# A change to a kernel

A Trainium2 kernel in raw Bass. Each change is traced through the code before it is run; then its result is given, and at the end why.

## The inputs

From the reference program:

~~~python
D_MODEL = 1024
BATCH = 1
SEQ = 512
DEPTH = 2
DEC_BATCH = 8
DEC_SEQ = 1
PAST_LEN = 2048
PAGE_SIZE = 128
D_SSM = D_MODEL // 2
SSM_GROUP = 16
N_GROUPS = D_SSM // SSM_GROUP
SSM_N = 64
N_HEADS = 8
HEAD_DIM = 64
D_ATT = N_HEADS * HEAD_DIM
IDX_HEADS = 8
IDX_DIM = 64
INDEX_TOPK = 256
Q_BLOCK = 32
IDX_SCALE = IDX_DIM ** -0.5 * IDX_HEADS ** -0.5
ATT_SCALE = HEAD_DIM ** -0.5
D_FF = 2816
EPS = 1e-6
IN_WIDTHS = (D_SSM, D_ATT, D_ATT, D_ATT, IDX_HEADS * IDX_DIM, IDX_DIM, IDX_HEADS, D_MODEL, D_MODEL)
IN_WIDTH = sum(IN_WIDTHS)
kernel_name = "hybrid_s5_dsa_macaron_decode_step"
_gather_rows = jax.vmap(lambda rows, ids: rows[ids])
~~~

The reference program's inputs, by name, type and shape:

~~~text
x_prompt: float32 [1, 512, 1024]
x_sample: float32 [8, 1, 1024]
cache_k: float32 [2, 160, 128, 8, 64]
cache_v: float32 [2, 160, 128, 8, 64]
cache_idx_k: float32 [2, 160, 128, 64]
state_ssm_re: float32 [2, 8, 32, 64]
state_ssm_im: float32 [2, 8, 32, 64]
page_table: int32 [8, 16]
c_prompt: float32 [1, 1024]
c_sample: float32 [8, 1024]
mod_w: float32 [2, 1024, 9216]
mod_b: float32 [2, 9216]
norm_pre: float32 [2, 3, 1024]
norm_post: float32 [2, 3, 1024]
ffn1_in: float32 [2, 1024, 5632]
ffn1_out: float32 [2, 2816, 1024]
w_in: float32 [2, 1024, 4680]
ssm_log_dt: float32 [2, 32]
ssm_a_re: float32 [2, 32, 64]
ssm_a_im: float32 [2, 32, 64]
ssm_b_re: float32 [2, 32, 64, 16]
ssm_b_im: float32 [2, 32, 64, 16]
ssm_c_re: float32 [2, 32, 16, 64]
ssm_c_im: float32 [2, 32, 16, 64]
ssm_d: float32 [2, 512]
glu_w: float32 [2, 512, 1024]
glu_v: float32 [2, 512, 1024]
w_branch_attn: float32 [2, 512, 1024]
w_out: float32 [2, 1024, 1024]
ffn2_in: float32 [2, 1024, 5632]
ffn2_out: float32 [2, 2816, 1024]
~~~

## The kernel

This version passes the check below. Parts that the changes do not touch are left out, as marked.

~~~python
import concourse.bass as bass
import concourse.mybir as mybir
import numpy as np
FP32 = mybir.dt.float32
FP32R = mybir.dt.float32r
BF16 = mybir.dt.bfloat16
I32 = mybir.dt.int32
ALU = mybir.AluOpType
ACT = mybir.ActivationFunctionType
AX = mybir.AxisListType
P = 128
EPS = 1e-6
BIG = 1e30
CAUSAL_FILL = -3.0e38
# ... lines 15 to 17 left out
        self.eng, self.sem, self.n, self.off = eng, sem, 0, None
# ... lines 19 to 24 left out
    def step(self, ins):
        self(ins)
        self.wait()
    def rolled(self, trips, per, body, first=0):
        n0 = self.n
        if trips - first > 1:
            with self.eng.Fori(first, trips - 1) as i:
                self.off = (i - first) * per if first else i * per
                body(i)
                assert self.n == n0 + per, (self.n - n0, per)
            self.off = None
            self.n = n0 + (trips - 1 - first) * per
        n1 = self.n
        body(trips - 1)
        assert self.n == n1 + per, (self.n - n1, per)
class Chunk:
    def __init__(self, base, shift, elems, in_place=False):
        self.slot, self.shift, self.elems, self.base, self.in_place = base % 4, shift, elems, base, in_place
    def number(self, plus=0):
        return self.base + plus if self.shift is None else self.shift + (self.base + plus)
# ... lines 45 to 47 left out
def build(nc, io, dims):
    (L, T, DEC, DM, DFF, DSSM, GC, NG, NS, H, HD, IH, IDX, PAST, PAGE, NPHYS, TOPK_P, TOPK_S) = dims
    KD = DM // P
    TOK = T + DEC
    HALF = TOK // 2
    TT = T // P
# ... lines 54 to 58 left out
    DA = H * HD
    HPAD = TOK
# ... lines 61 to 64 left out
    LC = 4
    BLK = 8 * P
# ... lines 67 to 72 left out
    phases, evicts_a, evicts_d = {}, {}, {}
    c = a = d = 0
    for name, chunks, elems, ea, ed in (
            ('mod', 4 * MOD_FIRST, BLK, MOD_FIRST, MOD_FIRST),
            ('f1i0', 4 * FH[0], BLK, FH[0], FH[0]), ('f1o0', 16, FH[0] // 2 * P, 8, 0),
# ... lines 78 to 90 stand in the diff
        return phases['qi'][0] <= base < phases['f2i0'][0]
    def chunk(name, j, i=0, stride=0):
        base = phases[name][0] + j
        if type(i) is int:
            base += i * stride
            return Chunk(base, None, sizes[base], in_place(base)) if base < CHUNKS else None
        return Chunk(base, i * stride, sizes[base], in_place(base))
    def sb(name, shape, dt=FP32):
        return nc.alloc_sbuf_tensor(name, shape, dt)
    x_at = (nc.sbuf_base + 31) // 32 * 32
    if x_at > nc.sbuf_base:
        nc.alloc_sbuf_tensor("align", [P, x_at - nc.sbuf_base], mybir.dt.uint8)
    xT = sb("xT", [P, KD, TOK])
    h_at = (nc.sbuf_base + 31) // 32 * 32
    h_hi = nc.alloc_sbuf_tensor("h_hi", [P, KD, HPAD], FP32R)
    l_at = (nc.sbuf_base + 31) // 32 * 32
    h_lo = nc.alloc_sbuf_tensor("h_lo", [P, KD, HPAD], FP32R)
# ... lines 108 to 113 left out
    ones = sb("ones", [P, P])
    sel18 = sb("sel18", [2 * NC, NC])
    samesample = sb("samesample", [P, P])
    before = sb("before", [P, P])
    pick_at = (nc.sbuf_base + 31) // 32 * 32
    pick = sb("pick", [DEC, DEC, P])
    spread = sb("spread", [DEC, P])
# ... lines 121 to 145 left out
    tmpn = nr("tmpn", [P, 2, TOK])
    hf = nr("hf", [P, 2, TOK])
    sq = nr("sq", [P, 2, TOK])
# ... lines 149 to 154 stand in the diff
    v_s = mr("v_s", [KIW, DA])
    qs_at = mr.at
    q_s = mr("q_s", [DEC, DA])
# ... lines 158 to 168 left out
    def over(name, shape, at, dt=FP32):
        return nc.alloc_sbuf_tensor_at(name, shape, dt, offset=at)
# ... lines 171 to 174 left out
    w_hi = over("w_hi", [P, 4, BLK], ring0 + 4 * BLK * 4, FP32R)
# ... lines 176 to 179 left out
    def lows(ch):
        return lo_over if ch.in_place else lo_apart
# ... lines 182 to 195 left out
    gT = mix("gT", [P, 2 * KD, TOK])
# ... lines 197 to 199 left out
    y_hi = over("y_hi", [P, KD // 2, TOK], u_at, FP32R)
# ... lines 201 to 203 left out
    y_lo = mix("y_lo", [P, KD // 2, TOK], FP32R)
# ... lines 205 to 229 left out
    qs = sq_("qs", [P, 2, DEC, IH])
    wdg = sq_("wdg", [DEC, DEC, IH])
# ... lines 232 to 235 left out
    mix.at = kk_at + LC * 2 * GC * 4 * 2
    knb = sk_("knb", [NS, P])
# ... lines 238 to 246 left out
    S = mix("S", [P, PAGE + 1])
# ... lines 248 to 272 left out
    cg = tail("cg", [P, 4])
    gi = tail("gi", [P, 2 * DEC], I32)
    vb = tail("vb", [P, 2, 2 * DEC])
    nsel8 = tail("nsel8", [P, DEC])
    assert tail.at <= ca_at
    tail.at = ca_at
# ... lines 279 to 282 left out
    eq = tail("eq", [P, PAGE + 1])
    gt = over("gt", [P, PAGE + 1], fin_at)
    sl = over("sl", [P, PAGE + 1], counting_at)
# ... lines 286 to 288 left out
    mx_hi = mx("mx_hi", [P, KD, TOK], FP32R)
    mx_lo = mx("mx_lo", [P, KD, TOK], FP32R)
    ar = Region(x_at, x_at + KD * TOK * 4)
    bias_at = ar.at
    bias = ar("bias", [P, TT, T])
    score_at = ar.at
# ... lines 295 to 301 left out
    ex = over("ex", [P, 2, T], lg_at + 2 * T * 4)
    K_BUFS = 3
# ... lines 304 to 310 stand in the diff
    ay = Region(qi_at, ylo_at)
    Lg = ay("Lg", [P, DEC, 2, H])
# ... lines 313 to 315 left out
    of_sample = ay("of_sample", [DEC * H, DEC])
    dg64 = ay("dg64", [DEC * H, DEC * H])
# ... lines 318 to 323 stand in the diff
    PS = nc.alloc_psum_tensor("PS", [P, 4, 2, 512])
    sems = {}
    def sem(name):
        if name not in sems:
            sems[name] = nc.alloc_semaphore(name)
        return sems[name]
# ... lines 330 to 412 left out
    hi_done, lo_done, chunk_used = sem("hi_done"), sem("lo_done"), sem("chunk_used")
    ev_a, ev_d = sem("ev_a"), sem("ev_d")
    act_own, dve_own = sem("act_own"), sem("dve_own")
    vec_in, vec_turned, vec_ready = sem("vec_in"), sem("vec_turned"), sem("vec_ready")
# ... lines 417 to 424 stand in the diff
                            'w_branch_attn', 'w_out')}
    kout_sent = [sem(f"kout_sent{q}") for q in range(2)]
# ... lines 427 to 455 stand in the diff
    w_turned, nk_used = sem("w_turned"), sem("nk_used")
    mod_added, exd_zeroed, heads_masked, att_s_done = (sem(n) for n in ("mod_added", "exd_zeroed", "heads_masked", "att_s_done"))
# ... lines 458 to 466 left out
    def trips(eng, n, body):
        with eng.Fori(0, n - 1) as i:
            body(i)
        body(n - 1)
    def layer(l):
        lds = bass.ds(l, 1)
        def rows_of(name, k0, nk, col, width):
            return W[name][lds, k0 * P if type(k0) is int else 0:(k0 + nk) * P if type(k0) is int else nk * P,
                           bass.ds(col, width)].rearrange("a (k p) n -> p (a k) n", p=P)
# ... lines 476 to 478 left out
        with nc.Block() as block:
            @block.sync
            def _(sp):
                def load(ch, parts):
                    if in_place(ch.base - 4 if ch.shift is None else ch.base):
                        sp.wait_ge(chunk_used, ch.number(-3))
                    elif ch.shift is not None or ch.base >= 4:
                        sp.wait_ge(lo_done, ch.number(-3))
                    dst = stage[:, ch.slot, 0:ch.elems]
                    sp.dma_start(dst.rearrange("p (k n) -> p k n", k=parts.shape[1]), parts)\
                        .then_inc(stage_full[ch.slot], 16)
# ... lines 490 to 544 left out
                with sp.Fori(0, 2) as i:
# ... lines 546 to 553 stand in the diff
                out('ssm_im_prompt', finT[GP:2 * GP, :], lambda v: v.rearrange(flat).rearrange("(c p) -> c p", p=P), states_sent)
                sp.wait_ge(states_out, 2)
# ... lines 556 to 566 left out
                sp.wait_ge(rows_out, 1)
# ... lines 568 to 586 stand in the diff
            @block.scalar
            def _(act):
                own = Chain(act, act_own)
                def split(ch):
                    if ch is None:
                        return
                    act.wait_ge(stage_full[ch.slot], ch.arrivals())
                    if ch.shift is not None or ch.base >= 4:
                        act.wait_ge(chunk_used, ch.number(-3))
                    nc.scalar.activation(w_hi[:, ch.slot, 0:ch.elems], stage[:, ch.slot, 0:ch.elems], ACT.Copy)\
                        .then_inc(hi_done, 1)
                def std(n):
                    act.wait_ge(sumT_ready, n + 1)
                    own(nc.scalar.activation(stdT[:, 0:TT], PS[:, 3, 1, 16:16 + TT], ACT.Sqrt, bias=eps[:], scale=1.0 / DM))
                    nc.scalar.activation(stdT[0:DEC, TT:TT + 1], PS[0:DEC, 3, 1, 16 + TT:17 + TT], ACT.Sqrt,
                                         bias=eps[0:DEC, :], scale=1.0 / DM).then_inc(std_ready, 1)
# ... lines 603 to 607 left out
                def modulate(j):
                    for k in range(KD):
                        n = j * KD + k
                        act.wait_ge(xn_ready, n + 1)
# ... lines 612 to 619 stand in the diff
# ... lines 620 to 697 left out
                def copy_pair(dst, u, func=ACT.Copy, sem_=ev_a):
                    nc.scalar.activation(dst, PS[:, u, :, 0:HALF], func).then_inc(sem_, 1)
# ... lines 700 to 709 stand in the diff
                    act.wait_ge(c_turned2, 2)
                    for r, scale in enumerate((1.0, -1.0)):
                        nc.scalar.activation(C0[:, r].rearrange("p a b -> p (a b)"), PS[:, 2, r, :], ACT.Copy, scale=scale)\
                            .then_inc(ct_ready, 1)
# ... lines 714 to 720 stand in the diff
                        outputs_turned()
                    act.wait_ge(chunk_used, chunk('qi', u).number(1))
# ... lines 723 to 790 left out
                for u in range(8):
                    split(chunk('qk', u + 2))
                    act.wait_ge(chunk_used, chunk('qk', u).number(1))
                    copy_pair(halves((qT if u < 4 else kT)[:, u % 4:u % 4 + 1, :]), (u + 1) % 2)
# ... lines 795 to 802 stand in the diff
                    nc.scalar.activation(vP[:, t, :], PS[:, 1 + t // 2, t % 2, :], ACT.Copy).then_inc(ev_a, 1)
                nc.scalar.activation(v_s[0:DEC, :], PS[64:KIW, 3, 0, :], ACT.Copy).then_inc(ev_a, 1)
# ... lines 805 to 834 left out
                def exps(n):
# ... lines 836 to 839 left out
                    nc.scalar.activation(ex[:, n % 2, 0:nk], lg[:, n % 2, 0:nk], ACT.Exp, bias=att1[:, 1, n:n + 1],
                                         accum_out=att1[:, 2, n:n + 1]).then_inc(ex_ready, 1)
# ... lines 842 to 847 left out
                def attended(t):
# ... lines 849 to 882 stand in the diff
# ... lines 883 to 896 left out
            def _(pe):
                def mm(out, lhsT, rhs, start=True, stop=True):
                    return nc.tensor.matmul(out, lhsT, rhs, start=start, stop=stop)
# ... lines 900 to 935 left out
                def tile(pair, chunks, rhs, first=0, h_waits=None, between={}, before_rest=None):
                    x_hi, x_lo = rhs
                    total = sum(n for _, _, n, _ in chunks)
                    for ch, k0, n, M in chunks:
                        if k0 and before_rest is not None:
                            before_rest()
                        pe.wait_ge(lo_done, ch.number(1))
                        for k in range(n):
                            if h_waits is not None:
                                pe.wait_ge(h_lo_ready, h_waits + k0 + k + 1)
                            for w, x in ((w_hi, x_hi), (w_hi, x_lo), (lows(ch), x_hi)):
                                for half in range(2):
                                    last = mm(PS[0:M, pair, half, 0:HALF], w[:, ch.slot, k * M:(k + 1) * M],
                                              x[:, first + k0 + k, half * HALF:(half + 1) * HALF],
                                              start=(k0 + k == 0 and w is w_hi and x is x_hi),
                                              stop=(k0 + k == total - 1 and w is not w_hi))
                            if k == n - 1:
                                last.then_inc(chunk_used, 1)
                            if k in between:
                                between[k]()
                def evicted(phase):
                    pe.wait_ge(ev_a, evicts_a[phase])
                    if evicts_d[phase]:
                        pe.wait_ge(ev_d, evicts_d[phase])
# ... lines 960 to 1022 left out
                def parameters_turned():
# ... lines 1024 to 1036 stand in the diff
                            last = turn(PS[:, 2, r, t * P:(t + 1) * P], cx[:, r, t, :], P)
# ... lines 1038 to 1041 left out
                for u in range(4):
                    if u == 0:
# ... lines 1044 to 1050 stand in the diff
                         between={3: outputs_turned} if u == 1 else {})
# ... lines 1052 to 1069 left out
                def new_weights():
                    pe.wait_ge(ev_a, evicts_a['ki'] + 1)
# ... lines 1072 to 1079 stand in the diff
                    pe.wait_ge(pages_in, l * 16 + 16)
# ... lines 1081 to 1182 left out
                for j in range(4):
                    ch = chunk('v', j)
                    pe.wait_ge(lo_done, ch.number(1))
                    for t in range(TT + 1):
                        cols = slice(t * P, (t + 1) * P) if t < TT else slice(TOK - KIW, TOK)
                        out = PS[0:KIW, 3, 0, :] if t == TT else PS[:, 1 + t // 2, t % 2, :]
                        for k in range(2):
                            for w, x in ((w_hi, h_hi), (w_hi, h_lo), (lows(ch), h_hi)):
                                last = mm(out, x[:, 2 * j + k, cols], w[:, ch.slot, k * DA:(k + 1) * DA],
# ... lines 1192 to 1198 stand in the diff
                    last.then_inc(turned, 1)
# ... lines 1200 to 1204 left out
                    last = turn(PS[:, 3, 0, t * KIW:(t + 1) * KIW], kiT[0:KIW, t * P:(t + 1) * P], KIW)
# ... lines 1206 to 1217 stand in the diff
                    for s in range(PAGE // 4):
                        slot = q * (PAGE // 4) + s
# ... lines 1220 to 1251 left out
                def values(n):
# ... lines 1253 to 1256 left out
                    for b in range(t + 1):
# ... lines 1258 to 1270 stand in the diff
                    if n + 2 < len(units_):
                        logits(n + 2)
# ... lines 1273 to 1282 stand in the diff
                turn(PS[0:DEC * H, 1, 1, 0:P], b64[:, 0, :], P).then_inc(mx_turned, 1)
# ... lines 1284 to 1297 left out
                for f in range(4):
# ... lines 1299 to 1311 stand in the diff
                    for u in range(4):
                        pe.wait_ge(ev_a, i * 4 + (evicts_a['wo'] + u - 3))
                        tile(u, [(chunk('wo', u, i, 4), 0, KD, P)], (mx_hi, mx_lo))
# ... lines 1315 to 1320 left out
            def _(dve):
                own = Chain(dve, dve_own)
                def split(ch):
                    if ch is None:
                        return
                    dve.wait_ge(hi_done, ch.number(1))
                    nc.vector.tensor_tensor(lows(ch)[:, ch.slot, 0:ch.elems], stage[:, ch.slot, 0:ch.elems],
                                            w_hi[:, ch.slot, 0:ch.elems].bitcast(FP32), ALU.subtract).then_inc(lo_done, 1)
# ... lines 1329 to 1468 left out
                def V(i):
                    return sm[:, i, :]
# ... lines 1471 to 1479 left out
                def samples_operands():
# ... lines 1481 to 1490 left out
                    own(nc.vector.tensor_copy(knb[:].rearrange("p (b g) -> p b g", g=NPG),
                                              kiT[0:IDX, T:TOK].unsqueeze(2).to_broadcast([IDX, DEC, NPG])))
# ... lines 1493 to 1501 stand in the diff
                    ts(new2[:, 1:2], lastpage[:], -1.0, 3.0e38, ALU.add, ALU.mult)
# ... lines 1503 to 1536 left out
                def outputs_blocked():
                    dve.wait_ge(ssm_in, SSM_IN)
                    for r in range(2):
                        for q in range(2):
                            i = nc.vector.tensor_scalar(cx[:, r, :, q * NS:(q + 1) * NS], craw[:, r], parity[:, q:q + 1], None, ALU.mult)
                            if q == 0:
# ... lines 1543 to 1553 stand in the diff
                    ts(smi[:], V(4), float(1 / (2 * np.pi)), None, ALU.mult)
# ... lines 1555 to 1561 stand in the diff
                    ts(V(11), V(11), -2.0, 1.0, ALU.mult, ALU.add)
# ... lines 1563 to 1770 left out
                for u in range(8):
# ... lines 1772 to 1777 left out
# ... lines 1778 to 1784 stand in the diff
                own(nc.vector.tensor_copy(q_s[:], PS[0:DEC, 2, 1, :]))
# ... lines 1786 to 1791 left out
                for q in kout_sent:
# ... lines 1793 to 1812 stand in the diff
# ... lines 1813 to 1847 left out
                own.step(nc.vector.reduce_sum(nl[:], prn[:].rearrange("p (h d) -> p h d", d=HD), AX.X))
# ... lines 1849 to 1856 stand in the diff
# ... lines 1857 to 1873 left out
                def attended(t):
# ... lines 1875 to 1890 stand in the diff
                own(nc.vector.reduce_sum(of_sample[:], square.rearrange("p (b h) -> p b h", h=H), AX.X))
# ... lines 1892 to 1923 left out
                nc.vector.tensor_tensor(own_head[:].rearrange("p (h d) -> p h d", d=HD),
                                        PS[0:DEC * H, 0, 0, :].rearrange("p (h d) -> p h d", d=HD),
                                        of_head[:].unsqueeze(2).to_broadcast([DEC * H, H, HD]), ALU.mult).then_inc(heads_masked, 1)
# ... lines 1927 to 1959 stand in the diff
                        split(chunk('wo', u + 2, i, 4))
# ... lines 1961 to 2120 left out
def program(nc, shapes):
    io = {n: nc.dram_tensor(f"in_{n}", s, dt, kind="ExternalInput").ap() for n, (s, dt) in shapes.items()}
    B, T, DM = shapes['x_prompt'][0]
    DEC = shapes['x_sample'][0][0]
    L, NPHYS, PAGE, H, HD = shapes['cache_k'][0]
    IDX = shapes['cache_idx_k'][0][3]
    NG, NS = shapes['state_ssm_re'][0][2:]
    GC = shapes['ssm_b_re'][0][3]
# ... lines 2129 to 2131 left out
    IH = 8
# ... lines 2133 to 2152 left out
~~~

## The check

Each version is built for the chip and then run in the instruction-level simulator with its race detector on. The run must end, and the outputs must be finite and agree with the reference within bounds. A version can fail by a data race, a semaphore race, a deadlock, NaN or inf, wrong values, a read of memory that it has not written, or a refusal by the build. The simulator fills memory that was never written with NaN and refuses most reads of bytes that still belong to an earlier tile. The race detector takes semaphore waits and drains, with what follows from them, as order. Queue order serves between TensorE's matmuls and transposes, except in the row-tile case below; on another engine it does not order a compute instruction's write after an earlier compute instruction's read, whatever the distance. It also counts as data races, when nothing orders them, two engines on one PSUM bank and 32-partition quadrant, reads included; two matmuls from different row tiles of one tiling mode into one bank and quadrant; and two Pool instructions in which different Q7 cores both read or both write the same 16 partitions, the cores being counted from each operand's start partition. A wait on an engine's compute instruction covers its earlier compute instructions. Most reads of SBUF or PSUM bytes last written under another tensor's name are refused, padding included.

## Change 1, to the kernel above

~~~diff
--- before.py
+++ after.py
@@ -78,13 +78,14 @@
             ('f1i1', 4 * FH[1], BLK, FH[1], FH[1]), ('f1o1', 16, FH[1] // 2 * P, 0, 8),
             ('qi', 4, BLK, 4, 0), ('ki', 1, KD * KIW, 1, 0), ('u', 4, BLK, 4, 0), ('gates', 16, BLK, 16, 0),
             ('qk', 8, BLK, 8, 0), ('v', 4, BLK, 5, 0),
-            ('glu', 24, 4 * P, 8, 16), ('wo', 8, BLK, 8, 0),
+            ('glu', 16, 4 * P, 0, 0), ('br', 8, 4 * P, 0, 8), ('wo', 8, BLK, 8, 0),
             ('f2i0', 2 * FH[0], BLK, FH[0], FH[0]), ('f2o0', 16, FH[0] // 2 * P, 8, 0),
             ('f2i1', 2 * FH[1], BLK, FH[1], FH[1]), ('f2o1', 16, FH[1] // 2 * P, 0, 8)):
         phases[name] = (c, chunks, elems)
         evicts_a[name], evicts_d[name] = a, d
         c, a, d = c + chunks, a + ea, d + ed
     CHUNKS = c
+    q_hold = nc.dram_tensor("q_hold", (DEC, DA), FP32, kind="Internal").ap()
     x_hold = nc.dram_tensor("x_hold", (P, KD * TOK), FP32, kind="Internal").ap()
     sizes = [e for (_, n, e) in phases.values() for _ in range(n)]
     def in_place(base):
@@ -149,6 +150,7 @@
     ssum = nr("ssum", [P, TOK])
     diag = nr("diag", [P, TT, P])
     mr = Region(arena0, norm_end)
+    ki_at = mr.at
     kiT = mr("kiT", [P, TOK])
     kiD = mr("kiD", [P, TOK])
     vs_at = mr.at
@@ -304,7 +306,8 @@
     ROWS = 2 * DA * 4
     kv = [over(f"kv{i}", [P, 2, DA], at) for i, at in enumerate((
         kv0_at, l_at, l_at + ROWS, bias_at, bias_at + ROWS, lg_at, lg_at + ROWS, rv_at))]
-    prk = over("prk", [P, 2, DA], score_at)
+    prk = over("prk", [P, 2, DA], ki_at)
+    qb = over("qb", [P, 4, DA], score_at)
     Exd = over("Exd", [P, (2 * DEC + 2) * DEC * H], score_at)
     own_head = over("own_head", [DEC * H, DA], kout_at)
     prn = over("prn", [DEC, DA], kout_at)
@@ -318,6 +321,7 @@
     m64 = ay("m64", [DEC * H, 1])
     nl = ay("nl", [DEC, H])
     dgr = ay("dgr", [P, 2, P])
+    sg = ay("sg", [P, 2, HALF])
     nld = ay("nld", [DEC, DEC, H])
     pnd = ay("pnd", [DEC, DEC, H])
     sample_beside = {6 + 3 * b: b for b in range(DEC)}
@@ -417,8 +421,8 @@
     rows_copied, rows_turned = sem("rows_copied"), sem("rows_turned")
     sq_ready, sq_added, sumT_ready = sem("sq_ready"), sem("sq_added"), sem("sumT_ready")
     std_ready, diag_ready, rstd_ready = sem("std_ready"), sem("diag_ready"), sem("rstd_ready")
-    xn_ready, hf_ready, h_hi_ready, h_lo_ready, hs_ready = (sem(n) for n in (
-        "xn_ready", "hf_ready", "h_hi_ready", "h_lo_ready", "hs_ready"))
+    xn_ready, h_hi_ready, h_lo_ready, hs_ready = (sem(n) for n in (
+        "xn_ready", "h_hi_ready", "h_lo_ready", "hs_ready"))
     x_ready = sem("x_ready")
     hid_hi_ready, hid_lo_ready = sem("hid_hi_ready"), sem("hid_lo_ready")
     W = {n: io[n] for n in ('mod_w', 'ffn1_in', 'ffn1_out', 'ffn2_in', 'ffn2_out', 'w_in', 'glu_w', 'glu_v',
@@ -427,29 +431,31 @@
     (out_done, kout_ready, rows_out, turned, ssm_in, states_out, att_s_ready) = (
         sem(n) for n in ("out_done", "kout_ready", "rows_out", "turned", "ssm_in", "states_out",
                          "att_s_ready"))
-    (dt_ready, mag_asked, mag_ready, sin_asked, sin_ready, par_turned, h0_turned, h0_ready, cx_ready, bx_ready, c_turned2,
-     b_turned, bt_ready, ct_ready, e_ready, bu_ready, m_ready, w_ready, p_ready, c_done, yv_ready, y_hi_ready,
+    (dt_ready, angles_asked, mag_ready, sin_ready, raw_turned, h0_ready, cx_ready, bx_ready, c_turned2,
+     b_turned, bt_ready, ct_ready, bu_ready, m_ready, w_ready, p_ready, c_done, yv_ready, y_hi_ready,
      snew_ready, ys_done, st_turned) = (sem(n) for n in (
-         "dt_ready", "mag_asked", "mag_ready", "sin_asked", "sin_ready", "par_turned", "h0_turned", "h0_ready", "cx_ready",
-         "bx_ready", "c_turned2", "b_turned", "bt_ready", "ct_ready", "e_ready", "bu_ready", "m_ready",
+         "dt_ready", "angles_asked", "mag_ready", "sin_ready", "raw_turned", "h0_ready", "cx_ready",
+         "bx_ready", "c_turned2", "b_turned", "bt_ready", "ct_ready", "bu_ready", "m_ready",
          "w_ready", "p_ready", "c_done", "yv_ready", "y_hi_ready", "snew_ready", "ys_done", "st_turned"))
     (powers_ready, ca_ready, kk_done, t4_copied, t4_ready, s_ready, fin_ready, y_lo_ready, zeros_ready, pool_step) = (
         sem(n) for n in ("powers_ready", "ca_ready", "kk_done", "t4_copied", "t4_ready", "s_ready", "fin_ready",
                          "y_lo_ready", "zeros_ready", "pool_step"))
     SSM_IN = 16 * 9
     bl_ready = sem("bl_ready")
+    q_held, qb_in = sem("q_held"), [sem(f"qb_in{q}") for q in range(4)]
+    glu_used, sig_ready, part_ready = sem("glu_used"), sem("sig_ready"), sem("part_ready")
     x_spilled, x_back, states_sent = sem("x_spilled"), sem("x_back"), sem("states_sent")
     (idx_done, rl_ready, rl_used, causal_done, bias0, lg_done, neg_ready, ex_ready, pt_turned, pt_ready,
      pv_done, att_hi, att_lo) = (sem(n) for n in (
          "idx_done", "rl_ready", "rl_used", "causal_done", "bias0", "lg_done", "neg_ready", "ex_ready", "pt_turned", "pt_ready", "pv_done", "att_hi", "att_lo"))
     k_in, v_in = ([sem(f"{n}{q}") for q in range(N)] for n, N in (("k_in", K_BUFS), ("v_in", DEC)))
-    (page_rows_ready, pages_in, smp_ready, wd_done, nk_done, kt_turned, kt_ready, sc_done, sc_used, cnt_ready, tot_ready,
-     cmp_ready, cmp_summed, sel_ready, sel_summed, rv_ready, oh_ready, oh_used, gi_ready, qb_done, kg_used, vg_used,
+    (page_rows_ready, pages_in, smp_ready, first_scored, kt_turned, kt_ready, sc_done, sc_used, cnt_ready, tot_ready,
+     lanes_ready, lanes_summed, rv_ready, oh_ready, oh_used, gi_ready, kg_used, vg_used,
      nl_ready, nl_spread, mx_ready, mx_turned, mx_spread, sm_ready, es_done, es_ready, es_summed, pall_ready, att_s_hi,
      mixf_ready, mx_hi_ready, mx_lo_ready) = (sem(n) for n in (
-         "page_rows_ready", "pages_in", "smp_ready", "wd_done", "nk_done", "kt_turned", "kt_ready", "sc_done", "sc_used",
-         "cnt_ready", "tot_ready", "cmp_ready", "cmp_summed", "sel_ready", "sel_summed", "rv_ready", "oh_ready", "oh_used",
-         "gi_ready", "qb_done", "kg_used", "vg_used", "nl_ready", "nl_spread", "mx_ready", "mx_turned", "mx_spread",
+         "page_rows_ready", "pages_in", "smp_ready", "first_scored", "kt_turned", "kt_ready", "sc_done", "sc_used",
+         "cnt_ready", "tot_ready", "lanes_ready", "lanes_summed", "rv_ready", "oh_ready", "oh_used",
+         "gi_ready", "kg_used", "vg_used", "nl_ready", "nl_spread", "mx_ready", "mx_turned", "mx_spread",
          "sm_ready", "es_done", "es_ready", "es_summed", "pall_ready", "att_s_hi", "mixf_ready", "mx_hi_ready",
          "mx_lo_ready"))
     dgr_ready = sem("dgr_ready")
@@ -546,8 +552,13 @@
                     units('qk', 4, 'w_in', i * (4 * P) + W_Q, i, 4)
                 for j in range(4):
                     load(chunk('v', j), rows_of('w_in', 2 * j, 2, W_V, DA))
+                def glu_pair(m):
+                    for q, name in enumerate(('glu_w', 'glu_v')):
+                        load(chunk('glu', 2 * m + q), rows_of(name, 0, KD // 2, m * P, P))
                 def out(name, src, view, sent=out_done):
                     sp.dma_start(view(io[name][lds]), src).then_inc(sent, 16)
+                glu_pair(0)
+                glu_pair(1)
                 sp.wait_ge(states_out, 1)
                 flat = "a b g n -> (a b g n)"
                 out('ssm_re_prompt', finT[0:GP, :], lambda v: v.rearrange(flat).rearrange("(c p) -> c p", p=P), states_sent)
@@ -568,19 +579,32 @@
                 out('k_sample', k_s[:], lambda v: v.rearrange("a b t h d -> (a b t) (h d)"))
                 out('kidx_prompt', kiout[:], lambda v: v.rearrange("a b (t p) d -> p (a b t) d", p=P))
                 out('kidx_sample', w_s[:, 0:IDX], lambda v: v.rearrange("a b t d -> (a b t) d"))
+                sp.dma_start(q_hold, q_s[:]).then_inc(q_held, 16)
+                def query(b):
+                    if b >= 4:
+                        sp.wait_ge(kg_used, b - 3)
+                    sp.dma_start(qb[:, b % 4, :], q_hold[b:b + 1, :].partition_broadcast(P)).then_inc(qb_in[b % 4], 16)
+                sp.wait_ge(gi_ready, 1)
+                sp.wait_ge(q_held, 16)
+                for b in range(4):
+                    query(b)
+                glu_pair(2)
+                glu_pair(3)
+                for m in range(4, KD):
+                    query(m)
+                    glu_pair(m)
+                def branch(m):
+                    load(chunk('br', m), rows_of('w_branch_attn', 0, KD // 2, m * P, P))
+                for m in range(3):
+                    branch(m)
                 sp.wait_ge(out_done, 16 * 5)
                 sp.wait_ge(states_sent, 16 * 4)
                 for q in kout_sent:
                     sp.wait_ge(q, 16 * (TT // 2))
-                def branches(i):
-                    for m in range(4):
-                        for q, name in enumerate(('glu_w', 'glu_v', 'w_branch_attn')):
-                            load(chunk('glu', 3 * m + q, i, 12), rows_of(name, 0, KD // 2, (i * 4 + m) * P, P))
-                        if type(i) is int and i == m == 0:
-                            sp.wait_ge(att_s_ready, 1)
-                            sp.dma_start(xT[:].rearrange("p k n -> p (k n)"), x_hold).then_inc(x_back, 16)
-                branches(0)
-                branches(1)
+                sp.wait_ge(att_s_ready, 1)
+                sp.dma_start(xT[:].rearrange("p k n -> p (k n)"), x_hold).then_inc(x_back, 16)
+                for m in range(3, KD):
+                    branch(m)
                 with sp.Fori(0, 2) as i:
                     units('wo', 4, 'w_out', i * (4 * P), i, 4)
                 ffn(2)
@@ -612,8 +636,7 @@
                         if n >= 2:
                             act.wait_ge(h_lo_ready, n - 1)
                         a, b = preA[:, j, k, 0:1], modT[:, (3 * j) * KD + k, 0:1]
-                        nc.scalar.activation(hf[:, n % 2, 0:T], tmpn[:, n % 2, 0:T], ACT.Identity, bias=b, scale=a)\
-                            .then_inc(hf_ready, 1)
+                        nc.scalar.activation(hf[:, n % 2, 0:T], tmpn[:, n % 2, 0:T], ACT.Identity, bias=b, scale=a)
                         nc.scalar.activation(h_hi[:, k, 0:T], tmpn[:, n % 2, 0:T], ACT.Identity, bias=b, scale=a)\
                             .then_inc(h_hi_ready, 1)
                 split(chunk('mod', 0))
@@ -700,10 +723,10 @@
                 def halves(t):
                     return t.rearrange("p a (b n) -> p (a b) n", b=2)
                 def magnitudes():
-                    act.wait_ge(mag_asked, 1)
+                    act.wait_ge(angles_asked, 1)
                     nc.scalar.activation(sm[:, 6, :], sm[:, 3, :], ACT.Exp, scale=float(LC))
                     nc.scalar.activation(sm[:, 5, :], sm[:, 3, :], ACT.Exp).then_inc(mag_ready, 1)
-                    act.wait_ge(sin_asked, 1)
+                    act.wait_ge(angles_asked, 2)
                     nc.scalar.activation(sm[:, 9, :], sm[:, 8, :], ACT.Sin)
                     nc.scalar.activation(sm[:, 10, :], sm[:, 8, :], ACT.Sin, scale=0.5).then_inc(sin_ready, 1)
                 def outputs_turned():
@@ -714,7 +737,7 @@
                 for u in range(4):
                     split(chunk('qi', u + 2))
                     if u == 0:
-                        act.wait_ge(h0_turned, 1)
+                        act.wait_ge(raw_turned, 1)
                         nc.scalar.activation(h0T[:].rearrange("p a b -> p (a b)"), PS[:, 1, 1, 0:2 * P], ACT.Copy).then_inc(h0_ready, 1)
                         magnitudes()
                     if u == 2:
@@ -795,8 +818,7 @@
                     if u == 0:
                         y_upper(3)
                 for j in range(4):
-                    if j < 2:
-                        split(chunk('v', j + 2))
+                    split(chunk('v', j + 2))
                 act.wait_ge(fin_ready, 4)
                 act.wait_ge(chunk_used, chunk('v', 3).number(1))
                 for t in range(TT):
@@ -849,34 +871,34 @@
                     act.wait_ge(pv_done, (t + 1) * H)
                     nc.scalar.activation(h_hi[:, 4:8, t * P:(t + 1) * P], PS[:, 2, t % 2, :].rearrange("p (f q) -> p f q", f=4),
                                          ACT.Copy).then_inc(att_hi, 1)
+                def sigmoids(m):
+                    act.wait_ge(chunk_used, chunk('glu', 2 * m + 1).number(1))
+                    if m:
+                        act.wait_ge(part_ready, m)
+                    nc.scalar.activation(sg[:], PS[:, 3, :, 0:HALF], ACT.Sigmoid).then_inc(sig_ready, 1)
                 exps(0)
                 for n in range(NU):
                     if n + 1 < NU:
                         exps(n + 1)
                     turned_out(n)
+                    if n % 2 == 0:
+                        split(chunk('glu', n // 2 + 2))
+                    if n % 4 == 0 and n:
+                        sigmoids(n // 4 - 1)
                     if n % H == 2 and n > H:
                         attended(n // H - 1)
                 attended(TT - 1)
+                sigmoids(KD - 1)
                 act.wait_ge(sm_ready, 1)
                 nc.scalar.activation(Ex[:], Ex[:], ACT.Exp, scale=HD ** -0.5)
                 nc.scalar.activation(b64[:, 3, :], b64[:, 3, :], ACT.Exp, scale=HD ** -0.5).then_inc(es_done, 1)
                 act.wait_ge(att_s_done, 1)
                 last = nc.scalar.activation(h_hi[:, 4:8, T:TOK], PS[:, 1, 0, 0:4 * DEC].rearrange("p (f b) -> p f b", b=DEC), ACT.Copy)
                 last.then_inc(att_s_hi, 1)
-                split(chunk('glu', 0))
-                split(chunk('glu', 1))
-                def branch_tiles(i):
-                    for m in range(4):
-                        for q in range(3):
-                            split(chunk('glu', 3 * m + q + 2, i, 12))
-                        act.wait_ge(chunk_used, chunk('glu', 3 * m + 1, i, 12).number(1))
-                        act.wait_ge(ev_d, i * 8 + (evicts_d['glu'] + 2 * (m - 1)))
-                        nc.scalar.activation(tmpn[:, m % 2, :].rearrange("p (b n) -> p b n", b=2),
-                                             PS[:, (3 * m + 1) % 4, :, 0:HALF], ACT.Sigmoid).then_inc(ev_a, 1)
-                        act.wait_ge(mixf_ready, i * 4 + (m + 1))
-                        nc.scalar.activation(mx_hi[:, bass.ds(i * 4 + m, 1), :], sq[:, m % 2:m % 2 + 1, :], ACT.Copy)\
-                            .then_inc(mx_hi_ready, 1)
-                trips(act, 2, branch_tiles)
+                for m in range(KD):
+                    split(chunk('br', m + 2))
+                    act.wait_ge(mixf_ready, m + 1)
+                    nc.scalar.activation(mx_hi[:, m:m + 1, :], sq[:, m % 2:m % 2 + 1, :], ACT.Copy).then_inc(mx_hi_ready, 1)
                 def out_tiles(i):
                     for u in range(4):
                         split(chunk('wo', u + 2, i, 4))
@@ -1024,13 +1046,13 @@
                     pe.wait_ge(ssm_in, SSM_IN)
                     for r in range(2):
                         last = turn(PS[:, 1, 1, r * P:(r + 1) * P], h0raw[:, r, :], P)
-                    last.then_inc(h0_turned, 1)
+                    last.then_inc(raw_turned, 1)
                     pe.wait_ge(dt_ready, 1)
                     for q, bank in enumerate(((2, 1), (2, 0), (1, 0))):
                         last = turn(PS[:, bank[0], bank[1], 0:GP], praw[32 * q:32 * q + GP, :], GP, 32 * q)
-                    last.then_inc(par_turned, 1)
+                    last.then_inc(raw_turned, 1)
                 def outputs_turned():
-                    pe.wait_ge(mag_asked, 1)
+                    pe.wait_ge(angles_asked, 1)
                     for r in range(2):
                         pe.wait_ge(cx_ready, r + 1)
                         for t in range(4):
@@ -1044,7 +1066,7 @@
                         evicted('qi')
                     if u == 1:
                         pe.wait_ge(h0_ready, 1)
-                        pe.wait_ge(mag_asked, 1)
+                        pe.wait_ge(angles_asked, 1)
                     if u >= 2:
                         pe.wait_ge(ev_a, evicts_a['qi'] + u - 1)
                     tile(u % 2, [(chunk('qi', u), 0, KD, P)], (h_hi, h_lo), h_waits=KD if u == 0 else None,
@@ -1072,8 +1094,8 @@
                     turn(PS[0:DEC, 2, 0, 0:KIW], kiT[0:KIW, T:TOK], KIW).then_inc(w_turned, 1)
                 def new_keys():
                     pe.wait_ge(smp_ready, 1)
-                    mm(PS[:, 3, 0, 0:DEC * IH], spread[:], wdg[:].rearrange("p b h -> p (b h)")).then_inc(wd_done, 1)
-                    mm(PS[:, 3, 1, 0:DEC * IH], knb[:], qs[0:IDX, 0].rearrange("p b h -> p (b h)")).then_inc(nk_done, 1)
+                    mm(PS[:, 3, 0, 0:DEC * IH], spread[:], wdg[:].rearrange("p b h -> p (b h)")).then_inc(first_scored, 1)
+                    mm(PS[:, 3, 1, 0:DEC * IH], knb[:], qs[0:IDX, 0].rearrange("p b h -> p (b h)")).then_inc(first_scored, 1)
                 def first_slots():
                     pe.wait_ge(nk_used, 1)
                     pe.wait_ge(ct_ready, 2)
@@ -1192,7 +1214,7 @@
                                           start=(j == 0 and k == 0 and w is w_hi and x is h_hi),
                                           stop=(j == 3 and k == 1 and w is not w_hi))
                     last.then_inc(chunk_used, 1)
-                evicted('glu')
+                evicted('br')
                 for t in range(TT):
                     for f in range(4):
                         last = turn(PS[:, t // 2, t % 2, f * P:(f + 1) * P], kT[:, f, t * P:(t + 1) * P], P)
@@ -1206,12 +1228,12 @@
                 last.then_inc(turned, 1)
                 pe.wait_ge(kout_ready, TT)
                 pe.wait_ge(rows_out, 1)
-                pe.wait_ge(cmp_ready, 1)
+                pe.wait_ge(lanes_ready, 1)
                 mm(PS[:, 2, 0, 4:5], samesample[:], cg[:, 0:1])
-                mm(PS[:, 2, 0, 5:6], before[:], cg[:, 1:2]).then_inc(cmp_summed, 1)
-                pe.wait_ge(sel_ready, 1)
+                mm(PS[:, 2, 0, 5:6], before[:], cg[:, 1:2]).then_inc(lanes_summed, 1)
+                pe.wait_ge(lanes_ready, 2)
                 mm(PS[:, 2, 0, 8:9], before[:], cg[:, 2:3])
-                mm(PS[:, 2, 0, 16:16 + DEC], ones[:], nsel8[:]).then_inc(sel_summed, 1)
+                mm(PS[:, 2, 0, 16:16 + DEC], ones[:], nsel8[:]).then_inc(lanes_summed, 1)
                 def one_hots(q):
                     pe.wait_ge(rv_ready, 1)
                     pe.wait_ge(oh_ready, q + 1)
@@ -1258,13 +1280,22 @@
                         last = mm(PS[rows_of_head(h), 2, t % 2, h // 2 * P:(h // 2 + 1) * P], vP[:, b, h * HD:(h + 1) * HD],
                                   pT[:, n % 2, b * P:(b + 1) * P], start=(b == 0), stop=(b == t))
                     last.then_inc(pv_done, 1)
-                def spread_query(b):
-                    if b >= 2:
-                        pe.wait_ge(kg_used, b - 1)
-                    mm(PS[:, 3, b % 2, :], pick[:, b, :], q_s[:]).then_inc(qb_done, 1)
+                def fill(f):
+                    m, q = divmod(f, 4)
+                    which, half = q // 2, q % 2
+                    ch = chunk('glu', 2 * m + which)
+                    if which:
+                        pe.wait_ge(glu_used, m + 1)
+                    elif m:
+                        pe.wait_ge(sig_ready, m)
+                    pe.wait_ge(lo_done, ch.number(1))
+                    for k in range(KD // 2):
+                        for w, x in ((w_hi, y_hi), (w_hi, y_lo), (lows(ch), y_hi)):
+                            last = mm(PS[:, 3, half, 0:HALF], w[:, ch.slot, k * P:(k + 1) * P], x[:, k, half * HALF:(half + 1) * HALF],
+                                      start=(k == 0 and w is w_hi and x is y_hi), stop=(k == KD // 2 - 1 and w is not w_hi))
+                    if half:
+                        last.then_inc(chunk_used, 1)
                 pe.wait_ge(rl_ready, (TT - 1) * IH)
-                spread_query(0)
-                spread_query(1)
                 logits(0)
                 logits(1)
                 for n in range(len(units_)):
@@ -1273,10 +1304,10 @@
                     turn_scaled(n)
                     if n:
                         values(n - 1)
-                    if n - 2 in sample_beside and sample_beside[n - 2] + 2 < DEC:
-                        spread_query(sample_beside[n - 2] + 2)
+                    fill(n)
                 values(len(units_) - 1)
                 pe.wait_ge(att_lo, TT)
+                pe.wait_ge(sig_ready, KD)
                 pe.wait_ge(nl_ready, 1)
                 mm(PS[:, 1, 0, 0:DEC * H], ones[0:DEC, :], nld[:].rearrange("p b h -> p (b h)")).then_inc(nl_spread, 1)
                 pe.wait_ge(mx_ready, 1)
@@ -1299,13 +1330,10 @@
                     last = mm(PS[:, 1, 0, f * DEC:(f + 1) * DEC], own_head[:, f * P:(f + 1) * P], of_sample[:])
                 last.then_inc(att_s_done, 1)
                 pe.wait_ge(att_s_ready, 1)
-                with pe.Fori(0, 2) as i:
-                    ea, ed = evicts_a['glu'], evicts_d['glu']
-                    for v in range(12):
-                        pe.wait_ge(ev_a, i * 4 + (ea + (v - 2) // 3))
-                        pe.wait_ge(ev_d, i * 8 + (ed + (v - 4) // 3 + (v - 6) // 3 + 2))
-                        tile(v % 4, [(chunk('glu', v, i, 12), 0, KD // 2, P)], (h_hi, h_lo) if v % 3 == 2 else (y_hi, y_lo),
-                             first=KD // 2 if v % 3 == 2 else 0)
+                for v in range(KD):
+                    if v >= 4:
+                        pe.wait_ge(ev_d, evicts_d['br'] + v - 3)
+                    tile(v % 4, [(chunk('br', v), 0, KD // 2, P)], (h_hi, h_lo), first=KD // 2)
                 evicted('wo')
                 pe.wait_ge(mx_lo_ready, KD)
                 with pe.Fori(0, 2) as i:
@@ -1493,9 +1521,9 @@
                     own.wait()
                     dve.sem_inc(smp_ready, 1)
                 def new_keys():
-                    dve.wait_ge(wd_done, 1)
+                    dve.wait_ge(first_scored, 1)
                     own.step(nc.vector.tensor_copy(wd[:], PS[:, 3, 0, 0:DEC * IH]))
-                    dve.wait_ge(nk_done, 1)
+                    dve.wait_ge(first_scored, 2)
                     nc.vector.scalar_tensor_tensor(nkw[:], PS[:, 3, 1, 0:DEC * IH], 0.0, wd[:], ALU.max, ALU.mult).then_inc(nk_used, 1)
                     dve.wait_ge(nk_used, 1)
                     own.step(nc.vector.reduce_sum(new2[:, 0:1], nkw[:], AX.X))
@@ -1543,11 +1571,11 @@
                                 own(i)
                         i.then_inc(cx_ready, 1)
                 def angles():
-                    dve.wait_ge(par_turned, 1)
+                    dve.wait_ge(raw_turned, 2)
                     for q, bank in enumerate(((2, 1), (2, 0), (1, 0))):
                         own(nc.vector.tensor_copy(sm[:, q, :], PS[:, bank[0], bank[1], 0:GP]))
                     own.wait()
-                    nc.vector.tensor_tensor(V(3), V(2), V(0), ALU.mult).then_inc(mag_asked, 1)
+                    nc.vector.tensor_tensor(V(3), V(2), V(0), ALU.mult).then_inc(angles_asked, 1)
                     tt(V(4), V(2), V(1), ALU.mult)
                     C1 = 6.28125
                     C2 = 2 * np.pi - C1
@@ -1555,7 +1583,7 @@
                     own.step(nc.vector.tensor_copy(V(7), smi[:]))
                     stt(V(8), V(7), -C1, V(4), ALU.mult, ALU.add)
                     stt(V(8), V(7), float(-C2), V(8), ALU.mult, ALU.add)
-                    nc.vector.tensor_scalar(V(8), V(8), 3.1415925, -3.1415925, ALU.min, ALU.max).then_inc(sin_asked, 1)
+                    nc.vector.tensor_scalar(V(8), V(8), 3.1415925, -3.1415925, ALU.min, ALU.max).then_inc(angles_asked, 1)
                 def doubled_angles():
                     dve.wait_ge(sin_ready, 1)
                     tt(V(11), V(10), V(10), ALU.mult)
@@ -1778,7 +1806,7 @@
                     if u == 3:
                         sample_rows()
                     selection_step(17 + 2 * u)
-                for j in range(2):
+                for j in range(4):
                     split(chunk('v', j + 2))
                 dve.wait_ge(turned, TT + 1)
                 own(nc.vector.tensor_copy(k_s[:], PS[0:DEC, 2, 0, :]))
@@ -1793,20 +1821,20 @@
                     dve.wait_ge(q, 16 * (TT // 2))
                 least = cand[:].bitcast(FP32)
                 own(nc.vector.tensor_scalar(gt[:], S[:], least, 0.0, ALU.is_gt, ALU.add, accum_out=cg[:, 0:1]))
-                nc.vector.tensor_scalar(eq[:], S[:], least, 0.0, ALU.is_equal, ALU.add, accum_out=cg[:, 1:2]).then_inc(cmp_ready, 1)
-                dve.wait_ge(cmp_ready, 1)
+                nc.vector.tensor_scalar(eq[:], S[:], least, 0.0, ALU.is_equal, ALU.add, accum_out=cg[:, 1:2]).then_inc(lanes_ready, 1)
+                dve.wait_ge(lanes_ready, 1)
                 one_wide = ones[:, 0:1].to_broadcast([P, PAGE + 1])
                 own(nc.vector.tensor_tensor_scan(rk[:], one_wide, eq[:], 0.0, ALU.mult, ALU.add))
-                dve.wait_ge(cmp_summed, 1)
+                dve.wait_ge(lanes_summed, 1)
                 ts(cg[:, 3:4], PS[:, 2, 0, 4:5], -1.0, K, ALU.mult, ALU.add)
                 own.step(nc.vector.tensor_scalar(rk[:], rk[:], PS[:, 2, 0, 5:6], cg[:, 3:4], ALU.add, ALU.is_le))
                 tt(sl[:], eq[:], rk[:], ALU.mult)
                 tt(sl[:], sl[:], gt[:], ALU.add)
                 own(nc.vector.tensor_scalar(nsel8[:], owner[:], sl[:, PAGE:PAGE + 1], None, ALU.mult))
-                nc.vector.reduce_sum(cg[:, 2:3], sl[:], AX.X).then_inc(sel_ready, 1)
-                dve.wait_ge(sel_ready, 1)
+                nc.vector.reduce_sum(cg[:, 2:3], sl[:], AX.X).then_inc(lanes_ready, 1)
+                dve.wait_ge(lanes_ready, 2)
                 own.step(nc.vector.tensor_tensor_scan(rk[:], one_wide, sl[:], 0.0, ALU.mult, ALU.add))
-                dve.wait_ge(sel_summed, 1)
+                dve.wait_ge(lanes_summed, 2)
                 stt(gt[:], rk[:], PS[:, 2, 0, 8:9], sl[:], ALU.add, ALU.mult)
                 own(nc.vector.tensor_scalar(vb[:, 1, 0:DEC], PS[:, 2, 0, 16:16 + DEC], -1.0, BIG, ALU.add, ALU.mult))
                 x = gt[:, 0:PAGE]
@@ -1849,8 +1877,8 @@
                 nc.vector.tensor_tensor(nld[:], nl[:].unsqueeze(1).to_broadcast([DEC, DEC, H]), eye8, ALU.mult).then_inc(nl_ready, 1)
                 def key_logits(b):
                     dve.wait_ge(k_in[b % K_BUFS], arrived(b, K_BUFS))
-                    dve.wait_ge(qb_done, b + 1)
-                    nc.vector.tensor_tensor(prk[:], kv[b % K_BUFS][:], PS[:, 3, b % 2, :].unsqueeze(1).to_broadcast([P, 2, DA]), ALU.mult)\
+                    dve.wait_ge(qb_in[b % 4], 16 * (b // 4 + 1))
+                    nc.vector.tensor_tensor(prk[:], kv[b % K_BUFS][:], qb[:, b % 4, :].unsqueeze(1).to_broadcast([P, 2, DA]), ALU.mult)\
                         .then_inc(kg_used, 1)
                     dve.wait_ge(kg_used, b + 1)
                     own.step(nc.vector.reduce_sum(Lg[:, b], prk[:].rearrange("p c (h d) -> p c h d", d=HD), AX.X))
@@ -1875,16 +1903,34 @@
                     dve.wait_ge(att_hi, t + 1)
                     nc.vector.tensor_tensor(h_lo[:, 4:8, t * P:(t + 1) * P], PS[:, 2, t % 2, :].rearrange("p (f q) -> p f q", f=4),
                                             h_hi[:, 4:8, t * P:(t + 1) * P].bitcast(FP32), ALU.subtract).then_inc(att_lo, 1)
+                def halves_of(t):
+                    return t.rearrange("p a (b n) -> p (a b) n", b=2)
+                def gated_by_gate(m):
+                    dve.wait_ge(chunk_used, chunk('glu', 2 * m).number(1))
+                    g = halves_of(gT[:, m:m + 1, :])
+                    nc.vector.tensor_tensor(g, g, PS[:, 3, :, 0:HALF], ALU.mult).then_inc(glu_used, 1)
+                def gated_by_sigmoid(m):
+                    dve.wait_ge(sig_ready, m + 1)
+                    dve.wait_ge(glu_used, m + 1)
+                    g = halves_of(gT[:, m:m + 1, :])
+                    nc.vector.tensor_tensor(g, g, sg[:], ALU.mult).then_inc(part_ready, 1)
                 lowered(0)
                 for n in range(TT * H):
                     if n + 1 < TT * H:
                         lowered(n + 1)
                     scaled_diagonal(n)
+                    if n % 2 == 0:
+                        split(chunk('glu', n // 2 + 2))
+                    if n % 4 == 2:
+                        gated_by_gate(n // 4)
+                    if n % 4 == 1 and n > 4:
+                        gated_by_sigmoid(n // 4 - 1)
                     if n in sample_beside:
                         key_logits(sample_beside[n])
                     if n % H == 4 and n > H:
                         attended(n // H - 1)
                 attended(TT - 1)
+                gated_by_sigmoid(KD - 1)
                 dve.wait_ge(out_done, 16 * 5)
                 square = ident[0:DEC * H, 0:DEC * H]
                 own(nc.vector.reduce_sum(of_head[:], square.rearrange("p (b h) -> p h b", h=H), AX.X))
@@ -1927,33 +1973,18 @@
                 dve.wait_ge(att_s_hi, 1)
                 nc.vector.tensor_tensor(h_lo[:, 4:8, T:TOK], PS[:, 1, 0, 0:4 * DEC].rearrange("p (f b) -> p f b", b=DEC),
                                         h_hi[:, 4:8, T:TOK].bitcast(FP32), ALU.subtract).then_inc(att_s_ready, 1)
-                split(chunk('glu', 0))
-                split(chunk('glu', 1))
-                def branch_tiles(i):
-                    ea, ed = evicts_a['glu'], evicts_d['glu']
-                    for m in range(4):
-                        for q in range(3):
-                            split(chunk('glu', 3 * m + q + 2, i, 12))
-                        def two(t):
-                            return t.rearrange("p (b n) -> p b n", b=2)
-                        dve.wait_ge(ev_a, i * 4 + (ea + m + 1))
-                        nc.vector.tensor_tensor(two(hf[:, 0]), two(tmpn[:, m % 2]), PS[:, 3 * m % 4, :, 0:HALF], ALU.mult)\
-                            .then_inc(ev_d, 1)
-                        dve.wait_ge(ev_d, i * 8 + (ed + 2 * m + 1))
-                        own.step(nc.vector.tensor_tensor(hf[:, 0:1], hf[:, 0:1], gT[:, bass.ds(i * 4 + m, 1), :], ALU.mult))
-                        dve.wait_ge(chunk_used, chunk('glu', 3 * m + 2, i, 12).number(1))
-                        nc.vector.tensor_tensor(two(hf[:, 1]), PS[:, (3 * m + 2) % 4, :, 0:HALF],
-                                                halves_of(gT[:, bass.ds(i * 4 + (m + KD), 1), :]), ALU.mult).then_inc(ev_d, 1)
-                        dve.wait_ge(ev_d, i * 8 + (ed + 2 * m + 2))
-                        nc.vector.tensor_tensor(sq[:, m % 2], hf[:, 0], hf[:, 1], ALU.add).then_inc(mixf_ready, 1)
-                        dve.wait_ge(mixf_ready, i * 4 + (m + 1))
-                        dve.wait_ge(mx_hi_ready, i * 4 + (m + 1))
-                        at = bass.ds(i * 4 + m, 1)
-                        nc.vector.tensor_tensor(mx_lo[:, at, :], sq[:, m % 2:m % 2 + 1], mx_hi[:, at, :].bitcast(FP32),
-                                                ALU.subtract).then_inc(mx_lo_ready, 1)
-                def halves_of(t):
-                    return t.rearrange("p a (b n) -> p (a b) n", b=2)
-                own.rolled(2, 4, branch_tiles)
+                for m in range(KD):
+                    split(chunk('br', m + 2))
+                    dve.wait_ge(chunk_used, chunk('br', m).number(1))
+                    nc.vector.tensor_tensor(hf[:, m % 2, :].rearrange("p (b n) -> p b n", b=2), PS[:, m % 4, :, 0:HALF],
+                                            halves_of(gT[:, m + KD:m + KD + 1, :]), ALU.mult).then_inc(ev_d, 1)
+                    dve.wait_ge(ev_d, evicts_d['br'] + m + 1)
+                    dve.wait_ge(part_ready, KD)
+                    nc.vector.tensor_tensor(sq[:, m % 2], hf[:, m % 2], gT[:, m, :], ALU.add).then_inc(mixf_ready, 1)
+                    dve.wait_ge(mixf_ready, m + 1)
+                    dve.wait_ge(mx_hi_ready, m + 1)
+                    nc.vector.tensor_tensor(mx_lo[:, m:m + 1, :], sq[:, m % 2:m % 2 + 1], mx_hi[:, m:m + 1, :].bitcast(FP32),
+                                            ALU.subtract).then_inc(mx_lo_ready, 1)
                 clear_sum()
                 def out_tiles(i):
                     for u in range(4):
~~~

### Trace

1. Hunks in order.
- Phase table: `glu` 24 chunks (8, 16 evictions) becomes `glu` 16 (0, 0) plus `br` 8 (0, 8); new DRAM `q_hold`.
- Tensors: `prk` moves from `score_at` to `ki_at`; new `qb` [P,4,DA] at `score_at`; new `sg` in region `ay`.
- Semaphores: `hf_ready`, `e_ready`, `qb_done` go; five pairs are merged (`angles_asked`, `raw_turned`, `first_scored`, `lanes_ready`, `lanes_summed`); `q_held`, four `qb_in`, `glu_used`, `sig_ready`, `part_ready` come.
- SP: two GLU pairs loaded early, `q_s` sent to `q_hold`, eight broadcast reads, six more pairs, then `br` chunks and `x_back`.
- ACT: `modulate`, `v` splits, GLU splits and `sigmoids` inside attention, an unrolled `br` loop.
- PE: `fill(n)` in PSUM pair 3 replaces `spread_query`; `br` tiles.
- DVE: `key_logits` from `qb`, two gating steps, `br` loop.

2. Counts. Is chunk numbering still continuous? 16+8 = 24, so `wo` keeps its base. `v` has 4 chunks, so `chunk('v', 4)` and `('v', 5)` are glu 0 and 1, now split by both ACT and DVE in `j` = 2, 3. The attention loop splits `n // 2 + 2`: n=0 gives 2, n=16 gives 10, n=30 gives 17, which is br 1. The `br` loop splits br 2 to 9, the last two being wo 0 and 1, and `out_tiles` goes on from wo 2. `evicted('br')` waits on the totals after `v`, since `glu` adds none; `evicted('wo')` wants 8 more on `ev_d`, which the `br` loop supplies. The counts close.

3. Semaphore total. Removed: `hf_ready`, `e_ready`, `qb_done` and one from each of five pairs, 8. Added: 1+4+3 = 8. The total is unchanged.

4. Merged semaphores: can a wait be met by the wrong increment? `angles_asked` is raised twice by DVE, the second time after `V(8)`, and DVE is strict FIFO by the Trainium skill on TensorE. `raw_turned`, `first_scored` and `lanes_summed` are raised only by PE, whose matmuls the same page says start and complete in program order. The two `first_scored` matmuls both start at row 0 and write banks (3,0) and (3,1), so DVE reading (3,0) after the first meets no write there. The second `lanes_ready` increment follows DVE's wait on `lanes_summed` ≥ 1. These close. For `hf_ready`, the `h_hi_ready` increment is the next instruction on ACT and covers the `hf` write.

5. PSUM pair 3 by hand. PE f=0,1 (m=0) writes (3,0), (3,1) from chunk 0 and raises `chunk_used`. DVE at n=2 runs `gated_by_gate(0)` after that count, reads both banks, raises `glu_used` to 1. PE f=2 waits `glu_used` ≥ 1, writes chunk 1 in f=2,3. ACT at n=4 runs `sigmoids(0)` after chunk 1's count and raises `sig_ready`. PE f=4 waits `sig_ready` ≥ 1. Middle, m=4: f=16 waits `sig_ready` ≥ 4, f=18 waits `glu_used` ≥ 5. Last: gate 7 at n=30, f=30,31, `sigmoids(7)` after the loop, and PE waits `sig_ready` ≥ 8. The earlier users of pair 3 are covered where `spread_query` used to begin: `evicted('br')`, `kout_ready` and `rl_ready`. No bank conflict.

6. `sg` and `gT`. `sigmoids(m)` waits `part_ready` ≥ m before it rewrites `sg`; DVE reads `sg` after `sig_ready` ≥ m+1. The gate product in `gT` is read back after DVE's own `glu_used` wait, and the `br` sum after `part_ready` ≥ 8. First access to `gT`: ACT's gate evictions count in `ev_a`, PE waited on them, and `chunk_used` carries that to DVE. VectorE has one PSUM input per instruction; ACT writes `sg` in SBUF. Legal.

7. Do the engines wait in a circle? At iteration n, DVE's split waits ACT's split(n), behind `turned_out(n)`, behind PE `turn_scaled(n)`, which comes before `fill(n)`. PE `fill(4m+2)` waits DVE's gate at n=4m+2, which wants only `fill(4m+1)`. ACT's split of chunk n/2+2 wants chunk n/2-2 used, that is `fill(n-3)`. PE `fill(4m+4)` waits ACT `sigmoids(m)` at n=4m+4, again after `turn_scaled(n)`. The `lo_done` for chunk 2m+1 comes from n=4m-2, before its use at f=4m+2. No cycle.

8. SP feed. `query(4)` waits `kg_used` ≥ 1, the product at n=6; chunk 8 follows and is split at n=12. `query(5)`: n=9, chunk 10 split at n=16. `query(7)`: n=15, chunk 14 split at n=24. Chunk 15 needs chunk 11 used (f=23), split at n=26. Chunks 16 and 17 need f=25 and f=27, split at n=28 and n=30. br 2 needs f=29. Only then does SP wait `att_s_ready`. DVE raises that before its `br` loop and br 0 to 2 are already sent for, so br 3 and later come in time. The early `glu_pair(1)` needs v3 used, ahead of the `states_out` wait; whether something before v3 waits on `states_sent` lies in lines left out, and no printed line does.

9. `q_hold` and `qb`. The DMA of `q_s` comes after SP's `rows_out` wait; its increment is left out, but it follows the printed `q_s` copy by its place in the code or in lines left out. SP waits `q_held` ≥ 16 before reading DRAM, which the Trainium skill on DMA requires for a read of an earlier DMA's write. Each slot has its own `qb_in`, and slot b%4 is rewritten after `kg_used` ≥ b-3. DVE waits 16 for b < 4 and 32 after. The partition broadcast is a source, which may repeat.

10. Space under `qb`: 4·512·4 = 8192 bytes. The region has 8·520·4 = 16640, `bias` takes 8192, 8448 remain. It fits. Are the scores dead when SP writes? SP's guard is `sp.wait_ge(gi_ready, 1)`; the increment's place relative to DVE's last score read is left out. Before, `prk` in these bytes was protected by DVE's own waits. This is the one exposed place, and no printed line shows a live score after `gi_ready`.

11. `prk` at `ki_at`: 4096 bytes over `kiT` and `kiD`, 4160 bytes, so `v_s` is untouched. First written at n=6, after PE's turns of `kiT` and after the logits loop, which PE enters only past `rl_ready`. The `hf` writes in `br` fall on `v_s`, `q_s` and the first 64 bytes of `k_s`; the `q_s` DMA was finished before any `qb_in`, on which DVE waited.

12. `fill` reads `y_hi`, `y_lo` earlier than before. The ACT eviction counts of `qk` from u = 1 on follow `y_upper(3)`. For `y_lo`, glu 0's `lo_done` covers earlier DVE work; if another engine writes it, its wait is left out.

13. `br` loop. PE v=4 waits `ev_d` base+1, the release of pair 0; v=7 waits base+4. `sq[m % 2]` is rewritten after `mx_hi_ready` ≥ m-1 was waited on. Factors match: the gate from `glu_w`, sigmoid from `glu_v`, `gT[m]`, plus branch times `gT[m+KD]`.

14. Weighing. No certain fault was found. The riskiest new access is the `qb` write over the scores, closed by SP's `gi_ready` wait as far as the printed lines reach; next is the early read of `y_lo`, closed by `lo_done` if DVE wrote it. The forecast is a pass, with a data race as the alternative.

Verdict before the run: it passes the check (chance of passing: 66 in 100).

### Result

The version passed the check. It also gave the right result on a Trainium2 chip.

## Why change 1 passed

A near version deadlocked:

~~~text
DeadlockException: Deadlock detected!
simulate(): machine quiescent with 11 timeline(s) still parked — deadlock:
  Core 0: ACT waits for SP, SP waits for ACT.
  The program has branches, so an instruction said to be still to come may never run.
  Core 0: ACT is stuck at I-2562 (EventSemaphore, just before kernel.py:620): stage_full1 (Sem109) is 736 and must be >= 752. SP I-401 (DMACopy, kernel.py:494) adds 16 on each pass of its loop, and SP is stuck in that loop at I-14257; 29 more instructions would add to it.
[cut]
~~~

From that version to this one:

~~~diff
--- before.py
+++ after.py
@@ -558,4 +558,6 @@
                 def out(name, src, view, sent=out_done):
                     sp.dma_start(view(io[name][lds]), src).then_inc(sent, 16)
+                glu_pair(0)
+                glu_pair(1)
                 sp.wait_ge(states_out, 1)
                 flat = "a b g n -> (a b g n)"
@@ -579,6 +581,4 @@
                 out('kidx_sample', w_s[:, 0:IDX], lambda v: v.rearrange("a b t d -> (a b t) d"))
                 sp.dma_start(q_hold, q_s[:]).then_inc(q_held, 16)
-                glu_pair(0)
-                glu_pair(1)
                 def query(b):
                     if b >= 4:
~~~

The order most easily broken is between SP and the widened `v` loops. ACT and DVE now run `split(chunk('v', j + 2))` for `j` up to 3; `v` has four chunks, so `j` = 2 and 3 are GLU chunks 0 and 1. ACT does this before its `vP` evictions, and DVE before it copies `k_s`. SP must therefore send those chunks before it waits for anything made after the splits.

Here `glu_pair(0)` and `glu_pair(1)` precede `sp.wait_ge(states_out, 1)`. Their slots need only earlier chunks: GLU chunk 3 reuses the slot of `v` chunk 3, which PE finishes without a GLU chunk.

The near version sent the pairs after the `k_sample` and `kidx_sample` outputs and `q_hold`. The `k_s` that SP sends is written by DVE behind `split` of GLU chunk 0, and that split needs SP's load. The message says ACT waits for SP and SP for ACT, with `stage_full1` at 736 and 752 needed: one load of 16 is missing, likely GLU chunk 0. It does not name SP's wait; `kout_ready` is likely. The rule comes from the code: a load must be issued before any wait that depends on its consumer getting past it.

The trace in hindsight. The forecast was right. Steps 2 and 8 come nearest: step 2 sees the splits at `j` = 2, 3, and step 8 asks only whether early pairs could block SP, never that late ones would. Step 7 tests circles only inside the attention loop.

Step 11 is false in "after the logits loop": the first `prk` write, at n=6, is inside that 32-step loop; only its entry, past `rl_ready`, comes earlier. Step 10 calls the scores "the one exposed place" but leaves out `Exd`, also at `score_at`.

Steps 8, 9, 10 and 12 rested partly on left-out lines: what waits on `states_sent`, what raises `rows_out` and `gi_ready`, and who writes `y_lo`. The pass settles those doubts for the simulator. The other counts hold on recounting.

To carry over. When a loop that consumes loads is widened to prefetch the next phase, check that the loading queue issues those loads before any wait whose increment comes after the widened loop on the consuming engines.
